# A change to a kernel

A Trainium2 kernel in raw Bass. Each change is traced through the code before it is run; then its result is given, and at the end why.

## The inputs

From the reference program:

~~~python
D_MODEL = 1024
BATCH = 1
SEQ = 256
DEPTH = 2
N_MIXERS = 3
D_PLE = 256
NORM_EPS = 1e-6
Q_BLOCK = 128
NEG_INF = -1e30
MLA_HEADS = 16
MLA_Q_RANK = 384
MLA_KV_RANK = 256
MLA_NOPE = 64
MLA_ROPE = 32
MLA_V = 64
ROPE_THETA = 10000.0
DIL_PATTERNS = ((128, 1), (512, 4), (2048, 16))
DIL_GROUPS = len(DIL_PATTERNS)
DIL_HEADS = 16
DIL_HEAD_DIM = 64
REL_BUCKETS = 32
REL_MAX_DIST = 2048
FOX_HEADS = 16
FOX_HEAD_DIM = 64
D_FF = -(-8 * D_MODEL // (3 * 256)) * 256
GRID_W = 64
CTX_LEN = 256
EPS = 1e-6
NEG_INF_2 = -1e30
DA_HEADS = 4
DA_HEAD_DIM = 64
DA_QK_WIDTH = DA_HEADS * 2 * DA_HEAD_DIM
DA_V_WIDTH = DA_HEADS * 2 * DA_HEAD_DIM
ROPE_AXIS = DA_HEAD_DIM // 2
ROPE_HALF = ROPE_AXIS // 2
SG_CHUNK = 128
SG_GROUPS = 4
SG_WIDTH = 512
SG_GROUP_DIM = SG_WIDTH // SG_GROUPS
NA_HEADS = 8
NA_HEAD_DIM = 64
NA_WIDTH = NA_HEADS * NA_HEAD_DIM
NA_ROWS_MAX = 8
NA_COLS = 16
N_BRANCH = 3
BRANCH_WIDTH = 512
OFF_KA = 0
OFF_VA = OFF_KA + DA_QK_WIDTH
OFF_KC = OFF_VA + DA_V_WIDTH
def setup_inputs(seed=0):
    out = dict(first_inputs(seed))
    for name, value in second_inputs(seed + 1).items():
        if name != "x":
            out[name + "_2"] = value
    return out
def setup_inputs(seed=0):
    import zlib
    import numpy as np
    out = dict(_drawn_inputs(seed))
    spreads = {}
    factors = {'b_ada_2': 4.078,
     'g_norm_mix_2': 8.0,
     'g_norm_ffn_2': 8.0,
     'da_lambda_2': 8.0,
     'da_subln_g_2': 8.0,
     'sg_ln_g_2': 8.0,
     'sg_ln_b_2': 8.0,
     'sg_b_2': 8.0,
     'na_rpb_2': 8.0,
     'moe_b_group_2': 8.0,
     'moe_b_router_2': 8.0,
     'g_final_2': 2.823}
    for name, (base, spread) in spreads.items():
        noise = np.random.default_rng([zlib.crc32(name.encode()), seed]).standard_normal(out[name].shape)
        drawn = base * np.exp(spread * noise) if base else spread * noise
        out[name] = jnp.asarray(drawn.astype(out[name].dtype))
    for name, factor in factors.items():
        out[name] = (out[name] * factor).astype(out[name].dtype)
    return out
~~~

## The kernel

This version passes the check below. Parts that the changes do not touch are left out, as marked.

~~~python
import math
from contextlib import ExitStack
import numpy as np
import concourse.bass as bass
from concourse import mybir
F32 = mybir.dt.float32
F32R = mybir.dt.float32r
I32 = mybir.dt.int32
U32 = mybir.dt.uint32
ALU = mybir.AluOpType
ACT = mybir.ActivationFunctionType
X = mybir.AxisListType.X
P = 128
D = 1024
KD = D // P
SEQ = 256
LT = SEQ // P
CT = 256 // P
DEPTH = 2
EPS = 1e-6
NEG = -1e30
BANK = 512
# ... lines 23 to 35 left out
NE, NGRP, EPG, D_EXP = 32, 4, 8, 512
CAP = 64
MAX_TILES = LT + CT
MAX_OVER = MAX_TILES * P * 2 // CAP
# ... lines 40 to 43 left out
EG = 4
N_EG = NE // EG
# ... lines 46 to 49 left out
C_IDENT, C_FLIP, C_CAUSAL, C_NAMASK, C_UPPER = 0, 128, 256, 512, 576
# ... lines 51 to 65 left out
    half = 16
    inv = (np.float32(10000.0) ** (-np.arange(half, dtype=np.float32) / np.float32(half))).astype(np.float32)
    t = np.arange(SEQ)
    ar = (t // GRID_W).astype(np.float32)[:, None] * inv
# ... lines 70 to 96 left out
    def next(self, sem, by=1):
        self.n[sem.name] = self.n.get(sem.name, 0) + by
        return self.n[sem.name]
    def now(self, sem):
        return self.n.get(sem.name, 0)
class Gemm:
    def __init__(self, w, k_tiles, chunks, tiles, split=False):
        self.w, self.k_tiles, self.chunks, self.tiles, self.split = w, k_tiles, chunks, tiles, split
        self.groups = [(k, min(KG, k_tiles - k)) for k in range(0, k_tiles, KG)]
        self.first, self.first_split, self.ends = [], [], []
def columns(c0, c1, width=BANK):
    return [(c, min(width, c1 - c)) for c in range(c0, c1, width)]
def build_program(nc, I, out):
    ctx = ExitStack()
    with ctx:
        def sb(name, cols, dt=F32, rows=P):
            return ctx.enter_context(nc.sbuf_tensor(name, [rows, cols], dt))
# ... lines 114 to 117 left out
        def sem(name):
            return ctx.enter_context(nc.semaphore(name))
# ... lines 120 to 124 left out
        A, A_r = sb_twin("arena", 18432)
        GT, GT_r = sb_twin("gates", 4 * D)
        C = sb("constants", C_END)
        V = sb("vectors", V_END)
        hs = sb("scaled_rows", 2 * D)
# ... lines 130 to 140 left out
        pair = [ctx.enter_context(nc.psum_tensor(f"banks{2 * i}", [P, 2 * BANK], F32)) for i in range(4)]
        ps = [pair[i // 2][:, i % 2 * BANK:(i % 2 + 1) * BANK] for i in range(8)]
        route = sb("route", 96)
        route_u = sb("route_rows", 16, U32)
        route_i = sb("route_over", 32, I32)
        ys_dram = nc.dram_tensor("moe_y", [(NE + MAX_OVER) * CAP, D], F32, kind="Internal").ap()
        low_dram = nc.dram_tensor("x_low", [P, KD * MAX_TILES * P], F32R, kind="Internal").ap()
        zeros_dram = nc.dram_tensor("zeros", [P, D], F32, kind="Internal").ap()
# ... lines 149 to 153 left out
        ident = C[:, C_IDENT:C_IDENT + P]
# ... lines 155 to 160 left out
        def h_tile(t):
            return H[:, t * D:(t + 1) * D]
        def y_tile(t):
            return Y[:, t * D:(t + 1) * D]
        def xT(kt, t, tiles=MAX_TILES):
# ... lines 166 to 171 left out
        def ar(a, n):
            return A[:, a:a + n]
# ... lines 174 to 196 left out
        acc_ready, acc_used = sem("product_ready"), sem("product_used")
        tr_ready, tr_used = sem("transpose_ready"), sem("transpose_used")
        src_ready = sem("rows_ready")
# ... lines 200 to 205 left out
        dve_step, act_step, pool_step = sem("vector_step"), sem("scalar_step"), sem("pool_step")
# ... lines 207 to 221 left out
        inverse_ready, inverse_turned, inverse_copied = (sem("inverse_" + n) for n in ("ready", "turned", "copied"))
        rows_split = sem("rows_split")
        spread_ready = sem("expert_slots_marked")
        ys_out = [sem("expert_y_out_0"), sem("expert_y_out_1")]
        xt_ready, xg_ready = sem("expert_xT_ready"), sem("expert_xT_copied")
        gu_ready, esig_ready, hd_ready = sem("expert_gate_up"), sem("expert_sigmoid"), sem("expert_hidden")
        hT_ready, hTs_ready = sem("expert_hiddenT"), sem("expert_hiddenT_copied")
        d_ready, y_ready = sem("expert_down"), sem("expert_y_copied")
        route_ready = sem("route_ready")
# ... lines 231 to 237 stand in the diff
              for i in range(DEPTH)]
# ... lines 239 to 244 left out
        sq_ready, h_ready = sem("squares_ready"), sem("hidden_ready")
# ... lines 246 to 260 left out
        all_tiles = [LT + CT, LT]
# ... lines 262 to 284 left out
        ada, ada_place, ada_out, ada_turns, ada_number = {}, [], [], [], []
# ... lines 286 to 340 left out
        general = 0
# ... lines 342 to 350 stand in the diff
                    fill(once[n] if n < len(once) else order[(n - len(once)) % E_RING])
                last_high.append([split_ends[max(j for j in range(len(split_ends)) if high_place[j] == b)]
# ... lines 353 to 358 stand in the diff
                    ada_number.append(marks.next(acc_ready))
# ... lines 360 to 362 left out
            g.first.append(chunks)
# ... lines 364 to 372 left out
            if g.split:
                for end in g.ends[n]:
                    s = len(split_ends)
                    b = s % 4 if g in block_one else s % 2
                    before = [j for j in range(s) if high_place[j] == b]
                    high_free.append(split_ends[before[-1]] if before else None)
# ... lines 379 to 384 stand in the diff
        HT = 0
# ... lines 386 to 393 left out
        SG_W = YC + 1024
# ... lines 395 to 401 stand in the diff
        def own(e):
            return slice(e % 2 * CAP, (e % 2 + 1) * CAP)
        def other(e):
            return own(e + 1)
# ... lines 406 to 415 left out
        entry_order = [(2, 3, 0, 1), (0, 1, 2, 3)]
# ... lines 417 to 669 left out
        def _(pe):
# ... lines 671 to 677 left out
            def acc_bank():
                n = made.next(acc_ready)
                if n in in_upper:
                    pe.wait_ge(tr_used, made.now(tr_ready))
                    return acc_place(n)
                before = n - 8 if n - 4 in in_upper else n - 4
                if before > 0:
                    pe.wait_ge(acc_used, before)
                return acc_place(n)
# ... lines 687 to 819 left out
            def product(g, lhs, after=None, turned=None, inside=None):
                done = []
                def behind(n):
                    if after is not None:
                        after(n, done[n])
                    for p in ada_hosts.get((g, n), []):
                        pe.wait_ge(acc_used, ada_number[p])
                        transposes([ada_row(p)[:, j * P:(j + 1) * P] for j in range(4)])
# ... lines 828 to 833 left out
            def ada_piece(p, bank=None):
# ... lines 835 to 842 left out
                last.then_inc(acc_ready, 1)
            def transposes(srcs, m=P):
                bank = tr_bank()
# ... lines 846 to 856 stand in the diff
                        turned[t, k // 4] = tr_used, made.now(tr_ready)
                return turned
            def turn_chunk(g, wanted):
                tiles = g.tiles
                def after(n, done):
                    if wanted(n):
                        for place_, t in enumerate(tile_order(g, n)):
                            pe.wait_ge(acc_used, done - tiles + place_ + 1)
# ... lines 865 to 946 left out
                def turn(n, m):
                    pe.wait_ge(na_exp, 2 * (base + n) + m + 1)
                    if base + n > 0:
                        pe.wait_ge(na_copied[m], base + n)
                    for k in range(na_keys(steps[n][1])[1]):
                        last = nc.tensor.transpose(ps[4 + m][:, k * P:(k + 1) * P], na_probs(n, m)[:, k * P:(k + 1) * P],
                                                   ident)
                    last.then_inc(na_turned[m], 1)
# ... lines 955 to 1049 left out
            def experts(layer):
# ... lines 1051 to 1054 left out
                def turn(bank, e):
                    for k in range(4):
                        src = A[own(e), E_HD + k:E_HD + BANK:4]
                        dst = bank[:, k * CAP:(k + 1) * CAP]
                        if k == 0:
                            last = nc.tensor.matmul(dst, src, ident[own(e), own(e)], start=True, stop=True)
                        else:
                            last = nc.tensor.transpose(dst, src, ident[own(e), own(e)])
                    return last
# ... lines 1064 to 1091 left out
                def down(e):
                    par = e % 2
                    pe.wait_ge(hTs_ready, b + e + 1)
                    if e >= 1:
                        pe.wait_ge(y_ready, b + e)
# ... lines 1097 to 1106 left out
                for e in range(NE):
# ... lines 1108 to 1110 left out
                    gate_up(e, 1)
                    if e > 0:
# ... lines 1113 to 1126 stand in the diff
                            for t in range(tiles):
                                last = nc.tensor.matmul(ps[4][:, kt * CAP:(kt + 1) * CAP], x_block(t, kt),
# ... lines 1129 to 1139 left out
                        turn(ps[5], 0).then_inc(over["hiddenT"], 1)
                        pe.wait_ge(over["hiddenT_copied"], j + 1)
                        for half in range(2):
                            w = over_down(half)
                            for k in range(2 * half, 2 * half + 2):
                                for n in range(2):
                                    last = nc.tensor.matmul(halves(ps[2 + n], k),
                                                            A[:, E_HT + k * CAP:E_HT + (k + 1) * CAP],
                                                            w[:, k % 2, n * BANK:(n + 1) * BANK],
# ... lines 1149 to 1154 stand in the diff
            product(g_mla_a, two_tiles)
            pe.wait_ge(src_ready, seen.next(src_ready))
            for g in range(DIL_G):
                bank = tr_bank()
                nc.tensor.matmul(bank[0:DIL_H, 0:BIAS_LEN], A[0:64, 256 + g * DIL_H:256 + (g + 1) * DIL_H],
                                 A[0:64, 512 + g * BIAS_LEN:512 + (g + 1) * BIAS_LEN],
                                 start=True, stop=True).then_inc(tr_ready, 1)
            turn_rows(LT, MLA_QR // P)
            copied()
            def turn_kv(n, done):
                if n == 0:
# ... lines 1166 to 1168 left out
                    nc.tensor.transpose(bank[:, 0:DEPTH * 6 * KD], gate_rows[0:DEPTH * 6 * KD, 0:P],
                                        ident[0:DEPTH * 6 * KD, 0:DEPTH * 6 * KD]).then_inc(tr_ready, 1)
# ... lines 1171 to 1180 left out
            def close_block(i, g_o):
                opening, mid, ff = ada[("mla_o", "dil_o")[i]], ada[f"mid{i}"], ada[f"ff{i}"]
                if i == 0:
                    turned = turn_rows(LT, src=y_tile)
                else:
                    at = [(rows_split, seen.next(rows_split)) for _ in range(2)]
                    turned = {(t, g): at[g] for t in range(LT) for g in range(2)}
# ... lines 1188 to 1190 left out
                turned = turn_rows(LT)
# ... lines 1192 to 1202 left out
                turned = turn_rows(LT, src=h_tile)
                product(g_ple_g[i], two_split, turned=turned, inside=ff[3])
                pe.wait_ge(src_ready, seen.next(src_ready))
# ... lines 1206 to 1209 left out
            turned = turn_rows(LT)
            product(g_dil, two_split, turn_chunk(g_dil, lambda n: n % 6 < 4), turned, ada["dil"][3])
            dilated()
            close_block(1, g_dil_o)
            for i in range(DEPTH):
# ... lines 1215 to 1224 stand in the diff
                def mix_and_turn(n, done):
                    for t in range(tiles if n == 3 else 0):
                        pe.wait_ge(src_ready, seen.next(src_ready))
# ... lines 1228 to 1231 left out
                        last.then_inc(tr_ready, 1)
# ... lines 1233 to 1241 left out
                def first_branch():
                    pe.wait_ge(src_ready, seen.next(src_ready))
# ... lines 1244 to 1254 left out
                turned = turn_rows(tiles, src=y_tile)
                product_chunk(g_out[i], 0, x_late, turned)
                turned = {}
# ... lines 1258 to 1292 left out
                pe.wait_ge(src_ready, seen.next(src_ready))
# ... lines 1294 to 1297 left out
                for t in range(tiles):
                    nc.tensor.matmul(ranks(t + 1, tiles + 1), ones[:, :],
                                            ar(RT + t * NE, NE).unsqueeze(1).broadcast_to([P, tiles - t, NE]),
                                            start=t == 0, stop=False)
# ... lines 1302 to 1307 stand in the diff
            steps = [0]
# ... lines 1309 to 1313 left out
            def answer(dst, src, func, scale=1.0):
                act.wait_ge(act_req, seen.next(act_req))
                nc.scalar.activation(dst, src, func, scale=scale).then_inc(act_rep, 1)
# ... lines 1317 to 1483 left out
            for n in range(len(g_dil.chunks)):
                high_parts(g_dil, n)
                if n == 0:
                    ada_copy(ada["dil"][2])
# ... lines 1488 to 1497 stand in the diff
                answer(small[:, 36 + t:37 + t], small[:, 20 + t:21 + t], ACT.Sqrt)
            def scale_and_shift(layer, t):
                for g in range(2):
                    n = entry_turned[layer][t, g][1]
                    act.wait_ge(tr_ready, n)
                    for k in range(4 * g, 4 * g + 4):
                        dst = Y[:, (k * MAX_TILES + t) * P:(k * MAX_TILES + t + 1) * P]
                        last = nc.scalar.activation(dst, ps[4 + (n - 1) % 4][:, k % 4 * P:(k % 4 + 1) * P], ACT.Identity,
                                                    bias=ada_bank(layer, 0)[:, t // LT, k:k + 1],
                                                    scale=gain_column(layer, 0, t, k))
                    last.then_inc(x_turned, 1)
            def scale_and_shift_out(layer, t):
                for g in range(2 if t < all_tiles[layer] - 1 else 1):
                    n = route_turned[layer][t, g]
                    act.wait_ge(tr_ready, n)
                    for k in range(4 * g, 4 * g + 4):
                        last = nc.scalar.activation(xT(k, t), ps[4 + (n - 1) % 4][:, k % 4 * P:(k % 4 + 1) * P],
                                                    ACT.Identity, bias=ada_bank(layer, 2)[:, t // LT, k:k + 1],
                                                    scale=gain_column(layer, 1, t, k))
                    last.then_inc(route_x, 1)
            def entry(layer):
# ... lines 1519 to 1529 stand in the diff
                    if layer == 0 and n in (0, 2):
                        ada_copy(ada["entry"][n // 2])
                scale_and_shift(layer, order[MAX_TILES - 1])
            def expert_rows(layer, g, j):
                b, n = layer * NE, g * EG + j
                act.wait_ge(xt_ready, b + n + 1)
                if g >= 2:
                    act.wait_ge(gu_ready, b + (g - 1) * EG)
                a = E_XG + g % 2 * KD * EG * CAP + j * BANK
                nc.scalar.activation(A[:, a:a + BANK], pair_bank(n), ACT.Copy).then_inc(xg_ready, 1)
            def expert_halves(layer, e):
                b = layer * NE
                act.wait_ge(gu_ready, b + e + 1)
                if e == 0:
                    act.wait_ge(route_ready, layer + 1)
                if e >= 2:
                    act.wait_ge(hd_ready, b + e - 1)
                nc.scalar.activation(A[own(e), E_SUM:E_SUM + 2 * BANK], pair[0][other(e), :],
                                     ACT.Copy).then_inc(halves_ready, 1)
            def expert_sigmoid(layer, e):
                act.wait_ge(summed, layer * NE + e + 1)
                nc.scalar.activation(A[own(e), E_SG:E_SG + BANK], A[own(e), E_SUM:E_SUM + BANK],
                                     ACT.Sigmoid).then_inc(esig_ready, 1)
            def expert_y(layer, e):
# ... lines 1554 to 1560 stand in the diff
                expert_sigmoid(layer, e)
                if e > 0:
                    expert_y(layer, e - 1)
                if e // EG + 1 < N_EG:
                    expert_rows(layer, e // EG + 1, e % EG)
            for layer in range(DEPTH):
# ... lines 1567 to 1609 left out
                for g in range(2):
                    n = route_turned[layer]["back", tiles - 1, g]
                    act.wait_ge(tr_ready, n)
                    dst = ar(XTOK + (tiles - 1) * D, D).rearrange("p (r q) -> p r q", r=KD)[:, :, g * 64:(g + 1) * 64]
                    src = ps[4 + (n - 1) % 4][:, :].rearrange("p (q r) -> p r q", r=KD)
                    nc.scalar.activation(dst, src, ACT.Copy).then_inc(route_x, 1)
# ... lines 1616 to 1626 left out
                over, n_over = ov[layer], tiles * P * 2 // CAP
                act.wait_ge(route_ready, layer + 1)
# ... lines 1629 to 1635 stand in the diff
                                             ACT.Copy).then_inc(over["halves"], 1)
                        act.wait_ge(over["summed"], j + 1)
# ... lines 1638 to 1650 stand in the diff
        def _(pool):
            seen = Tally()
# ... lines 1653 to 1723 left out
            for layer in range(DEPTH):
# ... lines 1725 to 1760 left out
                for k in range(4):
                    mask_bias(k)
# ... lines 1763 to 1770 stand in the diff
                    pool.wait_ge(na_max, 2 * (base + biased[k - 4]) + 2)
                    load_bias(k)
# ... lines 1773 to 1775 left out
                nc.gpsimd.dma_start(A_r[:, XL:XL + KD * MAX_TILES * P], low_dram).then_inc(low_back, 16)
                pool.wait_ge(scratch_out, 16 * (DEPTH + DIL_G + layer + 1))
                nc.gpsimd.dma_start(GT[:, :], gate_dram[layer].partition_broadcast(P)).then_inc(gates_in, 16)
# ... lines 1779 to 1789 left out
                if layer + 1 < DEPTH:
                    row(I["da_lambda_2"][layer + 1].rearrange("a b -> (a b)"), 256)
                else:
# ... lines 1793 to 1819 stand in the diff
            tt, ts, stt = nc.vector.tensor_tensor, nc.vector.tensor_scalar, nc.vector.scalar_tensor_tensor
            copy, red = nc.vector.tensor_copy, nc.vector.tensor_reduce
            def v(ins, signal=dve_step):
                ins.then_inc(signal, 1)
                dve.wait_ge(signal, made.next(signal))
            def started(ins):
                ins.then_inc(dve_step, 1)
                made.next(dve_step)
            def say(signal):
                v(nc.vector.memset(small[:, 255:256], 0.0), signal)
            def product_bank():
                n = seen.next(acc_ready)
                dve.wait_ge(acc_ready, n)
                return acc_place(n)
            def turned_bank():
                n = seen.next(tr_ready)
                dve.wait_ge(tr_ready, n)
                return ps[4 + (n - 1) % 4]
# ... lines 1838 to 1856 left out
            def copy_turned(dst):
                bank = turned_bank()
                n = dst.shape[1]
                v(copy(dst, bank[0:dst.shape[0], 0:n * P].rearrange("p (k c) -> p k c", k=n)), tr_used)
# ... lines 1861 to 1867 stand in the diff
                        r = rows(step)[:, :width]
                        if root is not None:
                            root(step)
                        if scaled:
                            v(ts(r, src(step), small[:, 48 + step:49 + step], None, ALU.mult), src_ready)
                        else:
                            say(src_ready)
                    if step == 0:
                        continue
                    t = step - 1
                    for g in range(0, k_tiles, 4):
                        n = min(4, k_tiles - g)
                        d = dst(g // 4, t, n)
                        if gain is None and split is None:
                            copy_turned(d)
                            continue
                        bank = turned_bank()[:, 0:n * P].rearrange("p (k c) -> p k c", k=n)
                        if by_act:
                            dve.wait_ge(x_turned, seen.next(x_turned))
                            parts(*split(g // 4, t, n))
                            continue
                        if gain is None:
                            parts(*split(g // 4, t, n)[:2], bank)
                            continue
                        x = d if split is None else split(g // 4, t, n)[2]
                        done = dve_step if split is not None else tr_used
                        if shift is None:
                            v(tt(x, bank, spread(gain(t)[:, g:g + n], n, P), ALU.mult), done)
                        for k in range(n if shift is not None else 0):
                            ins = ts(x[:, k, :], bank[:, k, :], gain(t)[:, g + k:g + k + 1],
                                     shift(t)[:, g + k:g + k + 1], ALU.mult, ALU.add)
                            if k < n - 1:
                                started(ins)
                            else:
# ... lines 1902 to 1907 stand in the diff
                rstd(tiles, k_tiles * P)
                turn(tiles, src, dst, k_tiles, True, gain, shift, split)
            def low_parts(g, n):
                for i, (k0, kn) in enumerate(g.groups):
                    c, s, width = g.first[n] + i, g.first_split[n] + i, g.chunks[n][1]
# ... lines 1913 to 1929 left out
            def attention(units):
# ... lines 1931 to 1946 left out
                def combine(u):
                    unit = units[u]
                    dve.wait_ge(exp_ready, seen.next(exp_ready))
                    c = 80 + stat(units, u)
                    if unit.kind == "diff":
                        n = unit.n_keys
                        v(nc.vector.reciprocal(small[:, c + 1:c + 2], small[:, c + 1:c + 2]))
                        v(stt(small[:, c + 1:c + 2], small[:, c + 1:c + 2], small[:, 96:97], small[:, c:c + 1],
                              ALU.mult, ALU.mult))
                        v(stt(unit.probs[:, 0:n], unit.probs[:, BANK:BANK + n], small[:, c + 1:c + 2],
                              unit.probs[:, 0:n], ALU.mult, ALU.add), p_ready)
                    v(nc.vector.reciprocal(small[:, c:c + 1], small[:, c:c + 1]))
# ... lines 1959 to 2104 left out
            def prepare(layer):
# ... lines 2106 to 2112 left out
                for which in range(2):
                    gain = V[:, (V_MIX, V_FFN)[which] + layer * 8:(V_MIX, V_FFN)[which] + layer * 8 + 8]
                    for j in range(2):
                        c = ccol[:, (which * 2 + j) * 8:(which * 2 + j) * 8 + 8]
# ... lines 2117 to 2127 stand in the diff
                answered()
                v(nc.vector.reciprocal(small[:, col:col + 1], small[:, 36 + t:37 + t]))
# ... lines 2130 to 2146 stand in the diff
                    part = m // 2
                    sums = small[:, 112:120].rearrange("p (j c) -> p j c", j=4)
                    bank = turned_bank()[:, :].rearrange("p (j g r) -> p j r g", j=4, g=4)
                    v(red(sums, bank[:, :, 0:2, :], X, ALU.add), tr_used)
# ... lines 2151 to 2154 left out
            def close_block(i, g_o):
# ... lines 2156 to 2164 left out
                turn(LT, h_tile, x2, gain=lambda t: V[:, V_NG2 + i * 8:V_NG2 + i * 8 + 8], split=x2_parts,
                     root=root_of_squares)
# ... lines 2167 to 2356 left out
            def rope_axial(dst, bank, t, scratch):
                x = bank.rearrange("p (m a b e) -> p m a b e", m=8, a=2, b=2)
                turned = scratch[:, 512:1024]
# ... lines 2360 to 2376 left out
            def mark(layer, g):
# ... lines 2378 to 2380 left out
                iota = ar(IOTA, EG * CAP)
                for t in range(tiles):
                    slots_ = marks_of(g, t)
                    at = [route[:, ROWS + (k * MAX_TILES + t) * N_EG + g:ROWS + (k * MAX_TILES + t) * N_EG + g + 1]
# ... lines 2385 to 2387 left out
            def experts(layer):
                b = layer * NE
                def sums(e):
                    dve.wait_ge(halves_ready, b + e + 1)
                    part = A[own(e), E_SUM:E_SUM + 2 * BANK]
                    tt(part, pair[0][own(e), :], part, ALU.add).then_inc(summed, 1)
                def hidden(e):
# ... lines 2395 to 2399 left out
                    tt(hd, gate_, A[own(e), E_SG:E_SG + BANK], ALU.mult).then_inc(gated, 1)
                    dve.wait_ge(gated, b + e + 1)
                    tt(hd, A[own(e), E_SUM + BANK:E_SUM + 2 * BANK], hd, ALU.mult).then_inc(hd_ready, 1)
                def y_sum(e):
                    dve.wait_ge(y_half, b + e + 1)
                    part = A[own(e), E_Y:E_Y + D]
                    tt(part, pair[1][own(e), :], part, ALU.add).then_inc(y_ready, 1)
                def hidden_turned(e):
                    dve.wait_ge(hT_ready, b + e + 1)
# ... lines 2409 to 2414 stand in the diff
                        hidden_turned(e - 1)
                    sums(e)
                    if e % EG == 1 and e // EG + 2 < N_EG:
                        mark(layer, e // EG + 2)
                    hidden(e)
                    if e > 0:
# ... lines 2421 to 2426 stand in the diff
                some = dve.value_load(route_i[0:1, 0:1], min_val=0, max_val=n_over)
                with dve.If(some > 0):
                    dve.wait_ge(y_ready, b + NE)
                    dve.wait_ge(xt_ready, b + NE)
                    steps_ = all_tiles[layer] + 2
                    with dve.Fori(0, n_over) as j:
                        for t in range(all_tiles[layer]):
                            slots_ = marks_of(0, t)[:, 0:CAP]
                            at = [route[:, OVER_ROWS + k * MAX_TILES + t:OVER_ROWS + k * MAX_TILES + t + 1] for k in range(2)]
                            ts(slots_, ar(IOTA, CAP), at[0], None, ALU.is_equal).then_inc(over["vector_step"], 1)
# ... lines 2437 to 2440 left out
                        part = route[:, OVER_ROWS:OVER_ROWS + 2 * MAX_TILES]
                        ts(part, part, -float(CAP), None, ALU.add).then_inc(over["vector_step"], 1)
                        dve.wait_ge(over["vector_step"], counted(dve, steps_ * j + steps_ - 1))
                        dve.wait_ge(over["xT"], j + 1)
                        copy(A[:, E_XG:E_XG + 512], ps[4][:, :]).then_inc(over["xT_copied"], 1)
                        dve.wait_ge(over["halves"], j + 1)
                        part = A[own(0), E_SUM:E_SUM + 2 * BANK]
                        tt(part, pair[0][own(0), :], part, ALU.add).then_inc(over["summed"], 1)
# ... lines 2449 to 2451 left out
                        tt(hd, A[own(0), E_SUM:E_SUM + 512], A[own(0), E_SG:E_SG + 512],
                           ALU.mult).then_inc(over["vector_step"], 1)
                        dve.wait_ge(over["vector_step"], counted(dve, steps_ * j + steps_))
                        tt(hd, A[own(0), E_SUM + 512:E_SUM + 1024], hd, ALU.mult).then_inc(over["hidden"], 1)
# ... lines 2456 to 2462 stand in the diff
                lam_init = 0.8 - 0.6 * math.exp(-0.3 * layer)
                entry(layer)
# ... lines 2465 to 2827 left out
~~~

## The check

Each version is built for the chip and then run in the instruction-level simulator with its race detector on. The run must end, and the outputs must be finite and agree with the reference within bounds. A version can fail by a data race, a semaphore race, a deadlock, NaN or inf, wrong values, a read of memory that it has not written, or a refusal by the build. The simulator fills memory that was never written with NaN and refuses most reads of bytes that still belong to an earlier tile. The race detector takes semaphore waits and drains, with what follows from them, as order. Queue order serves between TensorE's matmuls and transposes, except in the row-tile case below; on another engine it does not order a compute instruction's write after an earlier compute instruction's read, whatever the distance. It also counts as data races, when nothing orders them, two engines on one PSUM bank and 32-partition quadrant, reads included; two matmuls from different row tiles of one tiling mode into one bank and quadrant; and two Pool instructions in which different Q7 cores both read or both write the same 16 partitions, the cores being counted from each operand's start partition. A wait on an engine's compute instruction covers its earlier compute instructions. Most reads of SBUF or PSUM bytes last written under another tensor's name are refused, padding included.

## Change 1, to the kernel above

~~~diff
--- before.py
+++ after.py
@@ -231,7 +231,7 @@
         zero_out = sem("zero_out")
         zeros_made, x_in = sem("zeros_made"), [sem(f"x_in_{t}") for t in range(LT)]
         gather_in = [sem(f"gather_in_{t}") for t in range(MAX_TILES)]
-        weighed, x_turned = sem("first_expert_weighed"), sem("x_scaled_and_shifted")
+        x_turned = sem("x_scaled_and_shifted")
         gated, halves_ready, summed, y_half = (sem("expert_" + n) for n in ("gated", "halves", "summed", "y_half"))
         ov = [{n: sem(f"over{i}_{n}") for n in ("marked", "vector_step", "w_in", "xT", "xT_copied", "gate_up", "halves", "summed",
                                                "sigmoid", "y_half", "hidden", "hiddenT", "hiddenT_copied", "down", "y_copied", "y_out")}
@@ -342,9 +342,10 @@
         chunks, marks, split_ends = 0, Tally(), []
         last_high = []
         high_place, high_free = [], []
-        in_upper = set()
+        in_upper, back_place = set(), {}
         for g, n in STREAM:
             if g == "experts":
+                n_layer = n
                 order = [4, 5, 6, 7] + [(general + n) % RING for n in range(RING)] + [8, 9, 10, 11]
                 once = order[:10] + [12, 13, 10, 11]
                 for n in range(6 * NE):
@@ -353,6 +354,8 @@
                                   for b in range(2)])
                 chunks += 6 * NE
                 marks.next(w_used, 4 * NE)
+                first = marks.now(acc_ready) + 1
+                back_place.update({m: (m - first) % 4 for m in range(first, marks.next(acc_ready, 2 * all_tiles[n_layer]) + 1)})
                 continue
             if g == "ada":
                 for _ in ada[n]:
@@ -379,6 +382,8 @@
                     high_place.append(b)
                     split_ends.append(end)
         def acc_place(n):
+            if n in back_place:
+                return ps[back_place[n]]
             return ps[(n - 1) % 4 + (4 if n in in_upper else 0)]
         KV, QT, KT, QROW, KROW, AROW = 0, 4096, 8192, 12288, 15360, 4096
         DQT, DKT, DV = 0, 6144, 12288
@@ -395,7 +400,18 @@
         E_XG, E_MARK, XTOK, RT = 6144, 4096, 0, 10240
         E_SUM, E_SG, E_HD, E_Y, E_HT, IOTA = RT, RT + 1024, RT + 1536, RT + 2048, RT + 3072, RT + 3584
         ROWS, OVER_ROWS = 8, 72
-        YG = 0
+        LATE = NE - 2
+        PICK, BACK, TERM = 6656, 7680, 8192
+        def gathered(t, k):
+            if t < LT:
+                return (hs, GT)[t][:, k * D:(k + 1) * D]
+            return A[:, ((t - LT) * 2 + k) * D:((t - LT) * 2 + k + 1) * D]
+        def picks(t, k):
+            return A[:, PICK + (2 * t + k) * P:PICK + (2 * t + k + 1) * P]
+        def back(t):
+            return A[:, BACK + t * P:BACK + (t + 1) * P]
+        def late_marks(t):
+            return A[:, E_MARK + t * P:E_MARK + (t + 1) * P]
         router_w = brow[:, 512:512 + 36 * KD]
         TMP = 5504
         REL = 1664
@@ -846,11 +862,13 @@
                 for n, src in enumerate(srcs):
                     last = nc.tensor.transpose(bank[0:m, n * P:(n + 1) * P], src, ident)
                 last.then_inc(tr_ready, 1)
-            def turn_rows(tiles, k_tiles=KD, src=rows, order=None, between=None):
+            def turn_rows(tiles, k_tiles=KD, src=rows, order=None, between=None, ahead=None):
                 turned = {}
                 for n, t in enumerate(order or range(tiles)):
                     if between is not None and n == 2:
                         ada_piece(between)
+                    if ahead is not None and n + 1 < tiles:
+                        ahead(n + 1)
                     pe.wait_ge(src_ready, seen.next(src_ready))
                     for k in range(0, k_tiles, 4):
                         transposes([src(n)[:, j * P:(j + 1) * P] for j in range(k, min(k + 4, k_tiles))])
@@ -1113,14 +1131,21 @@
                         down(e - 1)
                     if e // EG + 1 < N_EG:
                         dispatch(e // EG + 1, e % EG)
+                    if e == LATE - 1:
+                        pe.wait_ge(src_ready, seen.next(src_ready))
+                        pe.wait_ge(xg_ready, b + LATE)
+                        made.next(tr_ready)
+                        for t in range(tiles):
+                            last = nc.tensor.transpose(ps[7][:, t * P:(t + 1) * P], late_marks(t), ident)
+                        last.then_inc(tr_ready, 1)
                 turn_hidden(NE - 1)
                 down(NE - 1)
-                pe.wait_ge(y_ready, b + NE)
                 made.next(w_used, 4 * NE)
                 over, n_over = ov[layer], tiles * P * 2 // CAP
                 pe.wait_ge(route_ready, layer + 1)
                 some = pe.value_load(route_i[0:1, 0:1], min_val=0, max_val=n_over)
                 with pe.If(some > 0):
+                    pe.wait_ge(y_ready, b + NE)
                     with pe.Fori(0, n_over) as j:
                         pe.wait_ge(over["marked"], counted(pe, j + 1))
                         for kt in range(KD):
@@ -1149,6 +1174,18 @@
                                                             start=half == 0, stop=half == 1)
                         last.then_inc(over["down"], 1)
                         pe.wait_ge(over["y_copied"], j + 1)
+                    pe.wait_ge(over["y_out"], 16 * n_over + 64)
+                pe.wait_ge(src_ready, seen.next(src_ready))
+            def tokens_back(layer, t):
+                pe.wait_ge(gather_in[t], seen.next(gather_in[t], 32))
+                for half in range(2):
+                    bank = acc_bank()
+                    part = slice(half * BANK, (half + 1) * BANK)
+                    for k in range(2):
+                        nc.tensor.matmul(bank[:, :], picks(t, k), gathered(t, k)[:, part], start=k == 0, stop=False)
+                    pe.wait_ge(y_ready, (layer + 1) * NE)
+                    nc.tensor.matmul(bank[:, :], back(t), A[:, E_Y + half * BANK:E_Y + (half + 1) * BANK],
+                                     start=False, stop=True).then_inc(acc_ready, 1)
             pe.wait_ge(const_in, 48)
             turn_rows(LT)
             copied()
@@ -1215,10 +1252,16 @@
                 tiles = all_tiles[i]
                 if i == 0:
                     ada_piece(ada["entry"][0])
+                def before(n):
+                    tokens_back(i - 1, entry_order[i][n])
+                if i > 0:
+                    before(0)
                 pe.wait_ge(src_ready, seen.next(src_ready))
                 a = i * ADA_W + 8 * KD
                 transposes([ada_cols[:, a:a + 4 * KD]], m=4 * KD)
-                turned = turn_rows(MAX_TILES, order=entry_order[i], between=ada["entry"][1] if i == 0 else None)
+                turned = turn_rows(MAX_TILES, order=entry_order[i], between=ada["entry"][1] if i == 0 else None,
+                                   ahead=before if i > 0 else None)
+                pe.wait_ge(acc_used, made.now(acc_ready))
                 entry_turned.append(turned)
                 product(g_kv[i], x_early, turn_chunk(g_kv[i], lambda n: n in (0, 2)), turned)
                 turn_queries = turn_chunk(g_qz[i], lambda n: n > 1)
@@ -1302,6 +1345,8 @@
                 nc.tensor.matmul(bank[:, NE:tiles * NE], upper, ar(RT + NE, (tiles - 1) * NE), start=False,
                                  stop=True).then_inc(tr_ready, 1)
                 experts(i)
+            for t in range(LT):
+                tokens_back(DEPTH - 1, t)
         @block.scalar
         def _(act):
             seen, made = Tally(), Tally()
@@ -1488,10 +1533,6 @@
                     ada_copy(ada["dil"][3])
             dilated()
             close_block(1, g_dil_o)
-            def weigh(t):
-                act.wait_ge(gather_in[t], seen.next(gather_in[t], 32))
-                y = ar(YG + 2 * t * D, D)
-                nc.scalar.activation(y, y, ACT.Copy, scale=route[:, t:t + 1]).then_inc(weighed, 1)
             def square_and_root(t, scratch=sig_row):
                 act.wait_ge(h_ready, seen.next(h_ready))
                 square(h_tile(t), 8 + t, D, scratch)
@@ -1519,11 +1560,7 @@
                 order = entry_order[layer]
                 high_parts(g_kv[layer], 0)
                 root_table()
-                if layer > 0:
-                    weigh(order[0])
                 for n in range(MAX_TILES):
-                    if layer > 0 and n + 1 < MAX_TILES:
-                        weigh(order[n + 1])
                     square_and_root(order[n])
                     if n > 0:
                         scale_and_shift(layer, order[n - 1])
@@ -1554,7 +1591,7 @@
                 b = layer * NE
                 act.wait_ge(d_ready, b + e + 1)
                 if e >= 2 or layer:
-                    act.wait_ge(ys_out[e % 2], 16 * (b // 2 + e // 2))
+                    act.wait_ge(ys_out[e % 2], 16 * (layer * LATE // 2 + e // 2))
                 nc.scalar.activation(A[own(e), E_Y:E_Y + D], pair[1][other(e), :], ACT.Copy).then_inc(y_half, 1)
             def expert_stage(layer, e):
                 expert_halves(layer, e)
@@ -1629,7 +1666,7 @@
                 some = act.value_load(route_i[0:1, 0:1], min_val=0, max_val=n_over)
                 with act.If(some > 0):
                     for n in range(2):
-                        act.wait_ge(ys_out[n], 16 * (layer + 1) * NE // 2)
+                        act.wait_ge(ys_out[n], 16 * (layer + 1) * LATE // 2)
                     with act.Fori(0, n_over) as j:
                         act.wait_ge(over["gate_up"], j + 1)
                         nc.scalar.activation(A[own(0), E_SUM:E_SUM + 2 * BANK], pair[0][other(0), :],
@@ -1638,13 +1675,11 @@
                         nc.scalar.activation(A[own(0), E_SG:E_SG + BANK], A[own(0), E_SUM:E_SUM + BANK],
                                              ACT.Sigmoid).then_inc(over["sigmoid"], 1)
                         act.wait_ge(over["down"], j + 1)
-                        nc.scalar.activation(A[own(0), E_Y:E_Y + D], pair[1][other(0), :],
+                        nc.scalar.activation(A[own(0), E_SUM:E_SUM + D], pair[1][other(0), :],
                                              ACT.Copy).then_inc(over["y_half"], 1)
                         act.wait_ge(over["y_out"], counted(act, 16 * j + 16))
                         act.wait_ge(over["y_out"], 16 * j + 16)
             root_table()
-            for t in range(LT):
-                weigh(t)
             for t in range(LT):
                 square_and_root(t)
         @block.gpsimd
@@ -1763,8 +1798,8 @@
                 row(I["da_subln_g_2"][layer], P)
                 if layer == 0:
                     pool.wait_ge(zeros_made, 16)
-                    nc.gpsimd.dma_start(ys_dram[NE * CAP:, :].rearrange("(r p) d -> p r d", p=P),
-                                        zeros_dram.unsqueeze(1).broadcast_to([P, MAX_OVER * CAP // P, D])
+                    nc.gpsimd.dma_start(ys_dram[LATE * CAP:, :].rearrange("(r p) d -> p r d", p=P),
+                                        zeros_dram.unsqueeze(1).broadcast_to([P, (NE - LATE + MAX_OVER) * CAP // P, D])
                                         ).then_inc(zero_out, 16)
                 base = na_before(layer)
                 for k in range(4, len(biased)):
@@ -1793,27 +1828,37 @@
                     row(I["g_final_2"])
                 if layer == 0:
                     pool.wait_ge(zero_out, 16)
-                for e in range(NE):
+                for e in range(LATE):
                     pool.wait_ge(y_ready, b + e + 1)
                     nc.gpsimd.dma_start(ys_dram[e * CAP:(e + 1) * CAP, :], A[own(e), E_Y:E_Y + D]).then_inc(ys_out[e % 2], 16)
                 for par in range(2):
-                    pool.wait_ge(ys_out[par], 16 * (layer + 1) * NE // 2)
+                    pool.wait_ge(ys_out[par], 16 * (layer + 1) * LATE // 2)
+                def gather(t, signal):
+                    for k in range(2):
+                        c = k * MAX_TILES + t
+                        nc.gpsimd.indirect_dma_start(
+                            out=gathered(t, k), out_offset=None, in_=ys_dram[:, :],
+                            in_offset=bass.IndirectOffsetOnAxis(ap=route_u[:, c:c + 1], axis=0)
+                        ).then_inc(signal, 16)
+                pool.wait_ge(route_ready, layer + 1)
+                for t in range(LT):
+                    gather(t, gather_in[t])
                 over, n_over = ov[layer], tiles * P * 2 // CAP
                 pool.wait_ge(route_ready, layer + 1)
                 some = pool.value_load(route_i[0:1, 0:1], min_val=0, max_val=n_over)
                 with pool.If(some > 0):
+                    for t in range(LT):
+                        pool.wait_ge(gather_in[t], 32 * (layer + 1))
                     with pool.Fori(0, n_over) as j:
                         pool.wait_ge(over["y_copied"], counted(pool, j + 1))
                         nc.gpsimd.dma_start(ys_dram[bass.ds(j * CAP + NE * CAP, CAP), :],
-                                            A[0:CAP, E_Y:E_Y + D]).then_inc(over["y_out"], 16)
+                                            A[0:CAP, E_SUM:E_SUM + D]).then_inc(over["y_out"], 16)
                         pool.wait_ge(over["y_out"], counted(pool, 16 * j + 16))
-                for t in range(tiles):
-                    for k in range(2):
-                        c = k * MAX_TILES + t
-                        nc.gpsimd.indirect_dma_start(
-                            out=ar(YG + (t * 2 + k) * D, D), out_offset=None, in_=ys_dram[:, :],
-                            in_offset=bass.IndirectOffsetOnAxis(ap=route_u[:, c:c + 1], axis=0)
-                        ).then_inc(gather_in[t], 16)
+                    for t in range(LT):
+                        gather(t, over["y_out"])
+                pool.wait_ge(xt_ready, b + NE)
+                for t in range(LT, tiles):
+                    gather(t, gather_in[t])
         @block.vector
         def _(dve):
             seen, made = Tally(), Tally()
@@ -1861,7 +1906,8 @@
             def parts(dst, low, src):
                 v(copy(dst, src))
                 v(tt(low, src, dst, ALU.subtract), tr_used)
-            def turn(tiles, src, dst, k_tiles=KD, scaled=True, gain=None, shift=None, split=None, root=None, by_act=False):
+            def turn(tiles, src, dst, k_tiles=KD, scaled=True, gain=None, shift=None, split=None, root=None, by_act=False,
+                     behind=None):
                 width = k_tiles * P
                 for step in range(tiles + 1):
                     if step < tiles:
@@ -1902,6 +1948,8 @@
                                 v(ins, done)
                         if split is not None:
                             parts(*split(g // 4, t, n)[:2], x)
+                    if behind is not None and step + 1 < tiles:
+                        behind(step + 1)
             def norm_turn(tiles, src, dst, k_tiles=KD, gain=None, shift=None, split=None):
                 for t in range(tiles):
                     square_sum(src(t), t, k_tiles * P)
@@ -2117,11 +2165,11 @@
                         v(tt(c, ada_bank(layer, 2 * which + 1)[:, j, :], gain, ALU.mult))
                         v(tt(c, c, gain, ALU.add))
             def combine(t):
-                dve.wait_ge(weighed, seen.next(weighed))
-                y1, y2 = (ar(YG + (2 * t + k) * D, D) for k in range(2))
-                v(stt(y1, y2, route[:, 4 + t:5 + t], y1, ALU.mult, ALU.add))
-                v(tt(y1, y1, GT[:, (2 + t // LT) * D:(3 + t // LT) * D], ALU.mult))
-                v(tt(h_tile(t), h_tile(t), y1, ALU.add), h_ready)
+                term = ar(TERM + t % 2 * D, D)
+                for half in range(2):
+                    a = (2 + t // LT) * D + half * BANK
+                    v(tt(term[:, half * BANK:(half + 1) * BANK], product_bank()[:, :], GT[:, a:a + BANK], ALU.mult), acc_used)
+                v(tt(h_tile(t), h_tile(t), term, ALU.add), h_ready)
             def root_of(t, col):
                 dve.wait_ge(sq_ready, seen.next(sq_ready))
                 v(ts(small[:, 20 + t:21 + t], small[:, 8 + t:9 + t], 1.0 / D, EPS, ALU.mult, ALU.add), act_req)
@@ -2130,17 +2178,19 @@
             def entry(layer):
                 order = entry_order[layer]
                 say(src_ready)
+                if layer > 0:
+                    combine(order[0])
                 v(copy(gate_rows[0:4 * KD, layer * P:(layer + 1) * P], turned_bank()[0:4 * KD, 0:P]), tr_used)
                 if layer > 0:
-                    combine(order[0])
+                    combine(order[1])
                 def root(n):
-                    if layer > 0 and n + 1 < MAX_TILES:
-                        combine(order[n + 1])
                     root_of(order[n], 48 + n)
+                def combine_next(n):
+                    combine(order[n])
                 def places(g, n, kn):
                     return x4_parts(Y_r[:, :], Y[:, :])(g, order[n], kn)
                 turn(MAX_TILES, lambda n: h_tile(order[n]), lambda g, n, kn: x4(g, order[n], kn), split=places, root=root,
-                     by_act=True)
+                     by_act=True, behind=combine_next if layer > 0 else None)
             def ada_spread(host, n):
                 for p in ada_hosts.get((host, n), []):
                     layer, m = pieces[p]
@@ -2409,6 +2459,20 @@
                     if e >= 2:
                         dve.wait_ge(d_ready, b + e - 1)
                     copy(A[:, E_HT + e % 2 * 256:E_HT + e % 2 * 256 + 256], ps[5][:, 0:256]).then_inc(hTs_ready, 1)
+                def mark_late():
+                    dve.wait_ge(xt_ready, b + 28)
+                    for t in range(all_tiles[layer]):
+                        at = [route[:, ROWS + (k * MAX_TILES + t + 1) * N_EG - 1:ROWS + (k * MAX_TILES + t + 1) * N_EG]
+                              for k in range(2)]
+                        second = ar(E_MARK + MAX_TILES * P, P)
+                        iota = ar(IOTA + LATE % EG * CAP, P)
+                        v(ts(late_marks(t), iota, at[0], route[:, t:t + 1], ALU.is_equal, ALU.mult))
+                        v(ts(second, iota, at[1], route[:, 4 + t:5 + t], ALU.is_equal, ALU.mult))
+                        v(tt(late_marks(t), late_marks(t), second, ALU.add), src_ready if t == all_tiles[layer] - 1 else dve_step)
+                def pick_tokens():
+                    for t in range(all_tiles[layer]):
+                        for k in range(2):
+                            v(ts(picks(t, k), ident, route[:, 4 * k + t:4 * k + t + 1], None, ALU.mult))
                 say(misc_ask)
                 for e in range(NE):
                     if e > 0:
@@ -2421,6 +2485,15 @@
                         y_sum(e - 1)
                     if e == 1 and layer + 1 < DEPTH:
                         prepare(layer + 1)
+                    if e == LATE - 5:
+                        mark_late()
+                    if e == LATE - 2:
+                        pick_tokens()
+                    if e == LATE:
+                        n = all_tiles[layer] * P
+                        turned_bank()
+                        v(copy(ar(BACK, n), ps[7][:, 0:n]), tr_used)
+                        say(src_ready)
                 hidden_turned(NE - 1)
                 y_sum(NE - 1)
                 over, n_over = ov[layer], all_tiles[layer] * P * 2 // CAP
@@ -2456,7 +2529,7 @@
                         dve.wait_ge(over["hiddenT"], j + 1)
                         copy(A[:, E_HT:E_HT + 256], ps[5][:, 0:256]).then_inc(over["hiddenT_copied"], 1)
                         dve.wait_ge(over["y_half"], j + 1)
-                        part = A[own(0), E_Y:E_Y + D]
+                        part = A[own(0), E_SUM:E_SUM + D]
                         tt(part, pair[1][own(0), :], part, ALU.add).then_inc(over["y_copied"], 1)
             for layer in range(DEPTH):
                 tiles = all_tiles[layer]
~~~

### Trace

1. Hunks in order.
- `weighed` is dropped. `back_place` is added, with 2·tiles numbers of `acc_ready` per layer.
- `LATE` = 30, PICK 6656..7680, BACK 7680..8192, TERM 8192..10240. Gathers go to `hs`, `GT` columns 0..2D and A 0..4096.
- PE: `ahead` hook, a transpose into `ps[7]` at e == 29, `y_ready` wait moved into the If, `tokens_back`.
- ACT: `weigh` removed, `ys_out` counts use LATE, the overflow y goes to E_SUM.
- Pool: zero fill from row 1920, 30 stores, early gathers, regather under `over["y_out"]`.
- DVE: `combine` reads products, `behind`, `mark_late`, `pick_tokens`, the BACK copy.

2. Do the DRAM shapes hold? MAX_OVER = 4·128·2/64 = 16, so rows 1920..3072 are 1152 = 9·128, and (2+16)·64/128 = 9. The rows of experts 30 and 31 stay zero in both layers, so their gathered share is 0. Pool waits `zero_out` 16 before any gather.

3. Does E_Y survive? E_Y = 12288..13312; expert 30 fills partitions 0..63 and 31 fills 64..127. ACT for e=30 waits `ys_out[0]` ≥ 16·15, and the even stores 0..28 number 15. Layer 1 e=0 and e=1 wait 240, also 15 each. The overflow loop now uses E_SUM (10240..11264), whose gate and up values are read before `over["hidden"]`, and `down` follows that; the next trip waits `y_out`. E_Y is kept.

4. Late marks. At e=25, DVE writes 4096..4608 and 4608..4736. That is group 6's mark buffer if buffers alternate by group, as the E_MARK to E_XG gap of 2048 suggests. The last mark call is e=21, group 7. Reads of group 6 end with dispatch at e=23, and `xt_ready` ≥ b+28 covers them. The column index ROWS+(4k+t+1)·8−1 is group 7's. IOTA+128 gives slots of experts 30 and 31, columns 0..127. The last `v` signals `src_ready`. Two pointer scalars come from `route`, both fp32, so the shared dtype that the Trainium skill requires for two Vector scalars is met.

5. Is `ps[7]` free at PE e=29? `pair_bank` is left out. If expert 31 used `ps[7]`, `xg_ready` b+30 alone would be short. But down(28) just before waits `y_ready` ≥ b+28; that is y_sum(27), after ACT's `expert_y(27)` in stage 28, behind `expert_rows(7, 3)` in stage 27. A wait covers earlier instructions, so all dispatch copies are complete under either mapping. DVE copies the bank at e=30, then `say(src_ready)`, which PE takes after the If.

6. Tallies. PE waits `src_ready` twice in `experts`; DVE signals it in `mark_late` and at e=30. `made.next(tr_ready)` matches one `turned_bank()` and one `tr_used`. DVE at e=30 needs PE at e=29, which needs only DVE e=25 and older work, so there is no cycle.

7. PICK and BACK lie in XG group 6 (6144..8192). Its last reader is gate_up(27). `pick_tokens` runs after sums(28), whose `halves_ready` came from ACT after `gu_ready` b+29. Group 7 uses 8192..10240. The overflow copy writes 6144..6656 and stops at PICK. TERM overlays group 7 only after experts end.

8. Product banks. For layer 0, eight numbers go to banks 0,1,2,3,0,1,2,3; layer 1 has four. Token tile 0 uses banks 0 and 1 right after down(31). Are ACT and DVE through with `pair[0]`? down(31) waits `hTs_ready` b+32, behind hidden(31), sums(31) and the ACT halves. Banks 2 and 3 are first written by tile 1, after tile 0's `pe.wait_ge(y_ready, (layer + 1) * NE)`, which covers `y_half` and y_sum(31). Tile 2 waits `acc_used` of tile 0. The return to ordinary places is guarded by `pe.wait_ge(acc_used, made.now(acc_ready))`. Whether STREAM's second item for "experts" is the layer is left out.

9. Numerics: lhsT = diag(weight) leaves each gathered row at its token; `back(t)` is [slot, token], so the third matmul adds weight times E_Y. start on k=0 and stop on the last share one bank. Products appear in the order 0,1,2,3 that `combine` consumes, since `entry_order[1]` is that.

10. Entry handshake, layer 1. PE: tokens 0, gate transpose, tokens 1, rows 0, tokens 2, rows 1, tokens 3, rows 2, rows 3. DVE: `say`, combine 0, gate copy, combine 1, step 0, step 1 then combine 2, step 2 then combine 3. Step 0 hits `continue`, so `behind` skips it, and combine 1 was made outside. Tokens 3 waits for combine 1. ACT's square of tile 2 needs combine 2; it scales tile 0 before that, so DVE's `x_turned` wait in step 1 is met. At n=2 ACT squares tile 2, answers DVE's root, then scales tile 1. No loop closes.

11. Gather targets. `hs` for t=0: is it overwritten too early? DVE's first row write in entry follows combine 0, which waited for both products. Of `GT`, combine reads columns 2D onward. Both are written and read under their own names. A 0..4096 is XTOK; Pool waits `xt_ready` b+NE, and overflow readers are past by `over["y_copied"]`.

12. Overflow. Pool waits both first gathers before writing overflow rows, then regathers with 4·16 = 64; PE waits 16·n_over+64. Pool has already waited 16·n_over, so ACT's last wait cannot be met by regather increments. The skipped branch leaves `gather_in` at 32 and 64.

13. Arena lifetime past entry: layer 1 Pool loads and ACT's `sig_row` are left out, so a collision with TERM or E_Y cannot be read off. DVE's product outputs follow the combines.

14. Weighed: no fault stands in the printed lines. The riskiest access is PE writing banks 0 and 1 after the `y_ready` wait left the common path; `pe.wait_ge(hTs_ready, b + e + 1)` in down(31) closes it. The remaining risk is in hidden arena users. The forecast is a pass.

Verdict before the run: it passes the check (chance of passing: 76 in 100).

### Result

The version passed the check.

## Why change 1 passed

A near version failed with a data race:

~~~text
PsumBankConflict: PSUM bank conflict (core 0): PE WRITE(banks2) and the earlier Activation READ(banks2) both use PSUM bank 2, partitions 0-31, and nothing orders them: the earlier instruction is Activation instruction #755 and engine PE is only synchronized with Activation instructions through #754.
Prior Instruction I-16569 : ACT Activation wait:S[expert_y_out_1]>=240 out=[dt.float32@arena_set+1191936:[[18432, 64], [1, 1024]]] in=[dt.float32@banks2_set:[[1024, 64], [1, 1024]], 0, 1, 0] func=ActivationFunctionType.Copy  update:S[expert_y_half]++1
[cut]
~~~

From that version to this one:

~~~diff
--- before.py
+++ after.py
@@ -343,5 +343,5 @@
         last_high = []
         high_place, high_free = [], []
-        in_upper = set()
+        in_upper, back_place = set(), {}
         for g, n in STREAM:
             if g == "experts":
@@ -355,5 +355,6 @@
                 chunks += 6 * NE
                 marks.next(w_used, 4 * NE)
-                marks.next(acc_ready, 2 * all_tiles[n_layer])
+                first = marks.now(acc_ready) + 1
+                back_place.update({m: (m - first) % 4 for m in range(first, marks.next(acc_ready, 2 * all_tiles[n_layer]) + 1)})
                 continue
             if g == "ada":
@@ -382,4 +383,6 @@
                     split_ends.append(end)
         def acc_place(n):
+            if n in back_place:
+                return ps[back_place[n]]
             return ps[(n - 1) % 4 + (4 if n in in_upper else 0)]
         KV, QT, KT, QROW, KROW, AROW = 0, 4096, 8192, 12288, 15360, 4096
@@ -1259,4 +1262,5 @@
                 turned = turn_rows(MAX_TILES, order=entry_order[i], between=ada["entry"][1] if i == 0 else None,
                                    ahead=before if i > 0 else None)
+                pe.wait_ge(acc_used, made.now(acc_ready))
                 entry_turned.append(turned)
                 product(g_kv[i], x_early, turn_chunk(g_kv[i], lambda n: n in (0, 2)), turned)
~~~

The easiest break is PE's first product after the experts. `tokens_back` issues both `picks` matmuls of a half before `pe.wait_ge(y_ready, (layer + 1) * NE)`, and that wait has left the common path after `down(NE - 1)`. Meanwhile `expert_y` for expert 31 may still be reading `pair[1]`, banks 2 and 3.

The near version let `(n - 1) % 4` choose the bank. Its message shows PE writing bank 2 against an ACT read of `banks2` that writes partitions from 64 at column 12288 (1191936 = 64·18432 + 12288). With the wait at 240 this is likely layer 0, expert 31. PE was ordered only through ACT #754, and the read is #755.

Here `(m - first) % 4` puts tile 0 in banks 0 and 1. Those are free once `down(31)` has waited for `hTs_ready`. Banks 2 and 3 come first with tile 1, behind tile 0's `y_ready` wait, which follows `y_half` and `y_sum(31)`. `pe.wait_ge(acc_used, made.now(acc_ready))` then covers layer 1's return to ordinary placement.

The deciding rule is one PSUM bank and 32-partition quadrant for one engine at a time. The message states it, and the Trainium skill's PSUM page gives the same pairing as a collision on trn2.

The trace in hindsight. The forecast was right. Step 8 decided it: tile 0 in banks 0 and 1, banks 2 and 3 only after `y_ready`. The near run shows that, with the same waits before tile 0, leaving the bank to `(n - 1) % 4` races.

Step 6 is false in "needs only DVE e=25 and older work". At e == 29 the transpose follows `down(28)`, which waits for `hTs_ready` b+29 from `hidden_turned(28)` in DVE's pass e=29, and for `y_ready` b+28 from pass 28. Both precede the copy at e=30, so no cycle forms.

Step 4's buffer alternation was inferred, and steps 5, 8 and 13 noted left-out lines. The pass settles step 13's doubt about arena users for the simulator only.

To carry over. When a wait moves behind the first matmuls of a new product, check which PSUM bank each of those matmuls takes and which engine may still be reading it. If a running number picks the bank, recount it from the start of the block and again where ordinary placement resumes.
